# Residual block: two gated feed-forwards around S5 and gated linear-attention mixing

A Trainium2 kernel in Tile, and a series of changes to it. Each change is traced through the code, then its result is given.

The kernel applies a residual block to 512 tokens of width 1024: a gated feed-forward, a mixing stage of S5 and gated linear attention, a second feed-forward and a final RMS norm. One loop walks the list `units`: DMA loads a unit's weights into a ring of five `raw` tiles, ScalarE and VectorE split them into high and low F32R parts, TensorE forms three products into PSUM banks, and `post` evacuates them. The generators `prep`, `s5` and `gl` advance after chosen units, so that their work fills gaps between the products. Most activations live in the 63 slots of tag `"g"`, where a tile takes a slot at its first write and gives it back after its last access. The waits between engines are derived from these accesses, so the order in which the code issues instructions fixes which value each read sees.

## The inputs

The reference program's inputs, by name, type and shape:

~~~text
x: float32 [1, 512, 1024]
ffn1_norm: float32 [1, 1024]
ffn1_w1: float32 [1, 1024, 2816]
ffn1_w3: float32 [1, 1024, 2816]
ffn1_w2: float32 [1, 2816, 1024]
mix_norm: float32 [1, 1024]
w_in: float32 [1, 1024, 4112]
s5_lambda_re: float32 [1, 32, 64]
s5_lambda_im: float32 [1, 32, 64]
s5_log_dt: float32 [1, 32]
s5_b_re: float32 [1, 32, 64, 16]
s5_b_im: float32 [1, 32, 64, 16]
s5_c_re: float32 [1, 32, 16, 64]
s5_c_im: float32 [1, 32, 16, 64]
s5_d: float32 [1, 32, 16]
s5_glu_w: float32 [1, 512, 512]
s5_glu_b: float32 [1, 512]
gla_a_up_w: float32 [1, 16, 256]
gla_a_up_b: float32 [1, 256]
gla_out_norm: float32 [1, 512]
proj_s5: float32 [1, 512, 1024]
proj_gla: float32 [1, 512, 1024]
w_out: float32 [1, 1024, 1024]
ffn2_norm: float32 [1, 1024]
ffn2_w1: float32 [1, 1024, 2816]
ffn2_w3: float32 [1, 1024, 2816]
ffn2_w2: float32 [1, 2816, 1024]
final_norm: float32 [1024]
~~~

## The kernel

This version passes the check below. Parts that the changes do not touch are left out, as marked.

~~~python
import numpy as np
import concourse.bass as bass
import concourse.tile as tile
from concourse import mybir
from concourse.masks import make_identity
F32 = mybir.dt.float32
F32R = mybir.dt.float32r
I32 = mybir.dt.int32
U8 = mybir.dt.uint8
AF = mybir.ActivationFunctionType
ALU = mybir.AluOpType
PSUM = bass.MemoryType.PSUM
P = 128
T = 512
KT = 8
NFF = 22
GROUPS1 = [6, 6, 5, 5]
GROUPS2 = [6, 6, 6, 4]
BLOCKS = [(0, 256), (256, 384), (384, 512)]
EPS = 1e-6
NSLOT = 63
MAGIC = 12582912.0
HALVES = [slice(0, 256), slice(256, 512)]
STEPS_S5 = [[("a", 0)], [("b", 0)], [("s", 0), ("a", 1)], [], [("b", 1), ("c", 0)], [("s", 1), ("a", 2)], [],
            [("b", 2), ("c", 1)], [("s", 2), ("a", 3)], [], [("b", 3), ("c", 2)], [("s", 3)], [], [("c", 3)]]
PREP_STEPS = 60
class Ring:
    def __init__(self, items):
        self.items = items
        self.n = 0
    def get(self):
        t = self.items[self.n % len(self.items)]
        self.n += 1
        return t
class Unit:
    def __init__(self, src, width, mm, post=None, split=None, load=None):
        self.src, self.width, self.mm, self.post = src, width, mm, post
        self.split, self.load = split, load
        self.raw = self.hi = self.lo = None
        self.urgent = False
def body(nc, tc, a):
    with tc.tile_pool(name="sb", bufs=1) as sb, \
            tc.tile_pool(name="ps", bufs=1, space=PSUM) as pp, \
            tc.manual_schedule():
        _body(nc, a, sb, pp)
def _body(nc, a, sb, pp):
    V, S, G, PE = nc.vector, nc.scalar, nc.gpsimd, nc.tensor
    def tt(out, x, y, op):
        V.tensor_tensor(out=out, in0=x, in1=y, op=op)
    def mul(out, x, y):
        tt(out, x, y, ALU.mult)
    def add(out, x, y):
        tt(out, x, y, ALU.add)
    def sub(out, x, y):
        tt(out, x, y, ALU.subtract)
    def stt(out, x, s, y, op0, op1):
        V.scalar_tensor_tensor(out=out, in0=x, scalar=s, in1=y, op0=op0, op1=op1)
    def ts(out, x, s1, s2=None, op0=ALU.mult, op1=None):
        if s2 is None:
            V.tensor_scalar(out=out, in0=x, scalar1=s1, scalar2=None, op0=op0)
        else:
            V.tensor_scalar(out=out, in0=x, scalar1=s1, scalar2=s2, op0=op0, op1=op1)
    def act(out, x, f, **kw):
        S.activation(out, x, f, **kw)
    raws = Ring([sb.tile([P, 1024], F32, name=f"raw{i}") for i in range(5)])
    his = Ring([sb.tile([P, 1024], F32R, name=f"hi{i}") for i in range(4)])
    los = Ring([sb.tile([P, 1024], F32R, name=f"lo{i}") for i in range(4)])
    vec = sb.tile([P, 40], F32, name="vec")
    s5p = sb.tile([P, 64], F32, name="s5p")
    idn = sb.tile([P, P], F32, name="idn")
    tri = sb.tile([P, P], F32, name="tri")
    mask = sb.tile([P, P], U8, name="mask")
    wup = sb.tile([P, 256], F32, name="wup")
    cst = sb.tile([P, 1], F32, name="cst")
    stat = sb.tile([P, 64], F32, name="stat")
    made = [0]
    def big():
        made[0] += 1
        return sb.tile([P, 4 * T], F32, tag="big", name=f"b{made[0]}", bufs=3)
    def get(dt=F32):
        made[0] += 1
        return sb.tile([P, T], dt, tag="g", name=f"g{made[0]}", bufs=NSLOT)
    m_t, co_re, co_im = big(), big(), big()
    def pair():
        return get(F32R), get(F32R)
    mmps = Ring([pp.tile([P, T], F32, name=f"mm{i}") for i in range(4)])
    spps = Ring([pp.tile([P, T], F32, name=f"sp{i}") for i in range(4)])
    g1, gm, g2, gf = (vec[:, 8 * i:8 * i + 8] for i in range(4))
    gno = vec[:, 32:36]
    bgl = vec[:, 36:40]
    c_mean = cst[:, 0:1]
    def newton(y, v, t):
        ts(y.bitcast(I32), v.bitcast(I32), -0.5, 1597463007.0, ALU.mult, ALU.add)
        for _ in range(3):
            mul(t, y, y)
            stt(t, t, -0.5, v, ALU.mult, ALU.mult)
            stt(y, t, 1.5, y, ALU.add, ALU.mult)
    def spread(bank, y, first, n):
        for j in range(n):
            PE.matmul(bank[:, j * P:(j + 1) * P], lhsT=y[:, first + j:first + j + 1].to_broadcast([P, P]), rhs=idn,
                      start=True, stop=True)
    class Norm:
        def __init__(self, also_ci=False):
            self.ci = also_ci
            self.acc = None
        def square(self, ap):
            self.sq = get()
            act(self.sq, ap, AF.Square)
        def gather(self):
            if self.acc is None:
                self.acc = self.sq
            else:
                add(self.acc, self.acc, self.sq)
        def factors(self, bank):
            acc = self.acc
            n = 8 if self.ci else 4
            for j in range(4):
                PE.matmul(bank[:, j:j + 1], lhsT=acc[:, j * P:(j + 1) * P], rhs=c_mean, start=True, stop=True)
            if self.ci:
                for j in range(4):
                    PE.matmul(bank[:, 4 + j:5 + j], lhsT=acc[:, j::4], rhs=c_mean, start=True, stop=True)
            self.y, v, t = stat[:, 0:n], stat[:, 16:16 + n], stat[:, 32:32 + n]
            ts(v, bank[:, 0:n], EPS, op0=ALU.add)
            newton(self.y, v, t)
        def broadcast(self, bank):
            spread(bank, self.y, 0, 4)
        def finish(self, bank):
            self.broadcast(bank)
            self.b = get()
            act(self.b, bank, AF.Copy)
# ... lines 131 to 138 left out
        def rest():
            if g is not None:
                stt(xs[m][1], h[m], g[:, m:m + 1], xs[m][0].bitcast(F32), ALU.mult, ALU.subtract)
            norm.sq = sq
            norm.gather()
# ... lines 144 to 146 left out
    def flush():
        while pending:
            pending.pop()()
    def hi_lo_scaled(x, g, h, l):
        act(h, x, AF.Copy, scale=g)
        stt(l, x, g, h.bitcast(F32), ALU.mult, ALU.subtract)
    def hi_lo(x, h, l):
        act(h, x, AF.Copy)
        sub(l, x, h.bitcast(F32))
    def mm3(out, wh, wl, xh, xl, start, stop):
        PE.matmul(out, lhsT=wh, rhs=xh, start=start, stop=False)
        PE.matmul(out, lhsT=wh, rhs=xl, start=False, stop=False)
        PE.matmul(out, lhsT=wl, rhs=xh, start=False, stop=stop)
    def gemm(out, u, xs, kts, nk, stride=P, off=0):
        for k in kts:
            c = k * stride + off
            mm3(out, u.hi[:, c:c + P], u.lo[:, c:c + P], xs[k][0], xs[k][1], k == 0, k == nk - 1)
    units = []
    def load(n):
        if n >= len(units):
            return
        u = units[n]
        u.raw = raws.get()
        if u.load is not None:
            u.load(u)
        else:
            nc.sync.dma_start(out=u.raw[:, 0:u.width], in_=u.src)
    def split(n):
        if n >= len(units):
            return
        u = units[n]
        if u.split is not None:
            u.split(u)
            return
        u.hi, u.lo = his.get(), los.get()
        w = u.width
        act(u.hi[:, 0:w], u.raw[:, 0:w], AF.Copy)
        sub(u.lo[:, 0:w], u.raw[:, 0:w], u.hi[:, 0:w].bitcast(F32))
# ... lines 185 to 187 left out
    def ffn(w1, w3, w2, groups, norm_key, lead, finish_tile, tail=False):
        gs = {}
        first = len(units)
        def g_post(f, pa, pb):
            rb = st[norm_key].b
            t1, s, t2 = get(), get(), get()
            mul(t1, pa[0], rb)
            act(s, t1, AF.Silu)
            stt(t2, pb[0], 0.5, rb, ALU.mult, ALU.mult)
            mul(t1, t2, s)
            gh, gl = pair()
            hi_lo(t1, gh, gl)
            gs[f] = (gh, gl)
        c0 = 0
        for q, nk in enumerate(groups):
            last = q == len(groups) - 1
            for f in range(c0, c0 + nk):
                pa, pb = [None], [None]
                ua = Unit(w1[f], 1024, None)
                ub = Unit(w3[f], 1024, None)
                def mm_a(u=ua, b=pa):
                    b[0] = mmps.get()
                    gemm(b[0], u, xs, range(KT), KT)
                def mm_b(u=ub, b=pb):
                    b[0] = mmps.get()
                    gemm(b[0], u, xs, range(KT), KT)
                ua.mm, ub.mm = mm_a, mm_b
                ub.post = lambda f=f, pa=pa, pb=pb: g_post(f, pa, pb)
                if f == 0:
                    lead(ua, ub, pa, pb)
                ub.urgent = f == c0 + nk - 1
                units.extend([ua, ub])
            if tail and last:
                tail_units(w2, c0, nk, gs)
                continue
            for m0 in range(0, KT, 2):
                us = [Unit(w2[m][:, c0 * P:(c0 + nk) * P], nk * P, None) for m in (m0, m0 + 1)]
                bs = [[None], [None]]
                def evac(m, b, q=q, last=last):
                    if tail and q == len(groups) - 2:
                        tail_rows(m, b[0])
                        return
                    add(h[m], h[m], b[0])
                    if last:
                        finish_tile(m)
                cols = [c0 + k for k in range(nk)]
                if m0 == 0:
                    def mm_0(us=us, bs=bs, nk=nk, cols=cols):
                        bs[0][0] = mmps.get()
                        gemm(bs[0][0], us[0], [gs.get(c) for c in cols], range(nk - 1), nk)
                    def mm_1(us=us, bs=bs, nk=nk, cols=cols):
                        bs[1][0] = mmps.get()
                        gl = [gs[c] for c in cols]
                        gemm(bs[1][0], us[1], gl, range(nk - 1), nk)
                        gemm(bs[0][0], us[0], gl, [nk - 1], nk)
                        gemm(bs[1][0], us[1], gl, [nk - 1], nk)
                    us[0].mm, us[1].mm = mm_0, mm_1
                    us[1].post = lambda bs=bs, e=evac: (e(0, bs[0]), e(1, bs[1]))
                else:
                    for i in (0, 1):
                        def mm_m(u=us[i], b=bs[i], nk=nk, cols=cols):
                            b[0] = mmps.get()
                            gemm(b[0], u, [gs[c] for c in cols], range(nk), nk)
                        us[i].mm = mm_m
                        us[i].post = lambda m=m0 + i, b=bs[i], e=evac: e(m, b)
                units.extend(us)
            c0 += nk
        return first
    S.dma_start(out=vec, in_=a["vec"])
    V.memset(cst[:, 0:1], 1.0 / 1024)
    act(stat[:, 0:1], cst[:, 0:1], AF.Silu)
    make_identity(nc, idn)
    def lead1(ua, ub, pa, pb):
        def no(u=None):
            return None
        ua.load = ub.load = no
        ua.split = ub.split = no
        ua.mm = no
        def mm():
            for u in (ua, ub):
                u.hi, u.lo = his.get(), los.get()
            pa[0], pb[0] = spps.get(), spps.get()
            part = lambda k: ((ua, ub)[k // 4], slice(k % 4 * 256, k % 4 * 256 + 256))
            for k in range(KT):
                u, c = part(k)
# ... lines 273 to 277 left out
            for k in range(KT):
# ... lines 279 to 282 left out
                for bank, o in ((pa[0], c.start), (pb[0], c.start + P)):
                    mm3(bank, u.hi[:, o:o + P], u.lo[:, o:o + P], xs[k][0], xs[k][1], k == 0, k == KT - 1)
            split(2)
            split(3)
            for k in range(KT):
                nrm.square(h[k])
                nrm.gather()
        ub.mm = mm
    def at_lead(first, key, k):
        us = units[first:first + k + 2]
        posts = [u.post for u in us if u.post is not None]
        for u in us:
            u.post = None
        us[k].post = lambda: st[key].factors(spps.get())
        us[k + 1].post = lambda: (st[key].finish(spps.get()), [f() for f in posts])
    def finish_ffn1(m):
        if m == 0:
            st["nm"] = Norm(also_ci=True)
        finish_h(m, gm, st["nm"])
# ... lines 302 to 306 left out
    def bc16(x, n):
        return x[:, :, None].to_broadcast([P, 16, n])
    def s5_prep():
# ... lines 310 to 362 left out
        mag = vexp(lx)
        free.extend([lx, dt])
        yield
        k, rr, z, sp, cp, q, o, e = (new() for _ in range(8))
        ts(k, th, 0.63661977236758134)
# ... lines 368 to 378 left out
        add(sp, sp, rr)
        yield
        ts(cp, z, 2.443315711809948e-5, -1.388731625493765e-3, ALU.mult, ALU.add)
        mul(cp, cp, z)
# ... lines 383 to 390 left out
        stt(q, q, -4.0, k, ALU.mult, ALU.add)
        yield
        sn, cs = new(), new()
        ts(e, q, 3.0, op0=ALU.is_equal)
# ... lines 395 to 408 left out
        mul(cs, cs, e)
        free.extend([k, rr, z, sp, cp, q, o, e, th])
        yield
        ar, ai, nr, den, fr, fi, t1 = (new() for _ in range(7))
        mul(ar, mag, cs)
        mul(ai, mag, sn)
        ts(nr, ar, 1.0, op0=ALU.subtract)
        mul(den, lre, lre)
        mul(t1, lim, lim)
        add(den, den, t1)
        V.reciprocal(den, den)
        mul(fr, nr, lre)
        mul(t1, ai, lim)
        add(fr, fr, t1)
        mul(fr, fr, den)
        mul(fi, ai, lre)
        mul(t1, nr, lim)
        sub(fi, fi, t1)
        mul(fi, fi, den)
        free.extend([nr, den, t1])
        yield
        v3 = lambda ap: ap.rearrange("p (r h) -> p r h", r=16)
        work = [get() for _ in range(4)]
        e_re, e_im = [work[0][:, 0:256], work[0][:, 256:512]], [work[1][:, 0:256], work[1][:, 256:512]]
        w1, w2 = work[2][:, 0:256], work[2][:, 256:512]
        ncim = work[3][:, 0:256]
        G.tensor_scalar(out=ncim, in0=c_im, scalar1=-1.0, scalar2=None, op0=ALU.mult)
        def cmul(o_re, o_im, x_re, x_im, s_re, s_im, neg=False):
            n = x_re.shape[2]
            sr, si = bc16(s_re, n), bc16(s_im, n)
            mul(v3(w1), x_re, sr)
            mul(v3(w2), x_im, si)
            sub(o_re, v3(w1), v3(w2))
            mul(v3(w1), x_im, sr)
            mul(v3(w2), x_re, si)
            add(o_im, v3(w1), v3(w2))
        xe = [[get() for _ in range(4)] for _ in range(2)]
        for x in xe[0] + xe[1]:
            G.memset(x, 0.0)
        halves = [slice(0, 64), slice(64, 128)]
        cmul(v3(e_re[0]), v3(e_im[0]), v3(b_re), v3(b_im), fr, fi)
        yield
        for j in range(4):
            er, ei = e_re[j % 2], e_im[j % 2]
            for src, dst in ((er, xe[0]), (ei, xe[1])):
                for b in range(4):
                    for gg, rows in enumerate(halves):
                        xv = dst[b].rearrange("p (r g i h) -> p r g i h", r=4, g=2, i=4)
                        G.tensor_copy(xv[rows, :, gg, 3 - j, :], v3(src)[rows, 4 * b:4 * b + 4])
            if j < 3:
                cmul(v3(e_re[(j + 1) % 2]), v3(e_im[(j + 1) % 2]), v3(er), v3(ei), ar, ai)
            yield
        cov = [x.rearrange("p (r g i h) -> p r g i h", r=16, g=2, i=4) for x in (co_re, co_im)]
        mv = m_t.rearrange("p (r g i h) -> p r g i h", r=16, g=2, i=4)
        x_re, x_im = v3(c_re), v3(c_im)
        for i in range(4):
            o_re, o_im = v3(e_re[i % 2]), v3(e_im[i % 2])
            cmul(o_re, o_im, x_re, x_im, ar, ai)
            for gg, rows in enumerate(halves):
                act(cov[0][rows, :, gg, i, :], o_re[rows], AF.Copy)
                act(cov[1][rows, :, gg, i, :], o_im[rows], AF.Copy, scale=-1.0)
            x_re, x_im = o_re, o_im
            yield
        r3 = e_re[1]
        for b in range(4):
            for src, dst in ((xe[0], et_re), (xe[1], et_im)):
                bank = spps.get()
                for j in range(4):
                    PE.transpose(bank[:, j * P:(j + 1) * P], src[b][:, j * P:(j + 1) * P], idn)
                dst.append(get())
                act(dst[b], bank, AF.Copy)
                yield
            bank = spps.get()
            for j in range(4):
                c = slice((4 * b + j) * 16, (4 * b + j + 1) * 16)
                o, w = bank[:, j * 16:j * 16 + 16], slice(j * P, (j + 1) * P)
                PE.matmul(o, lhsT=xe[0][b][:, w], rhs=c_re[:, c], start=True, stop=False)
                PE.matmul(o, lhsT=xe[1][b][:, w], rhs=ncim[:, c], start=False, stop=True)
            act(r3[:, b * 64:(b + 1) * 64], bank[:, 0:64], AF.Copy)
            yield
        for gg, rows in enumerate(halves):
            G.tensor_copy(mv[rows, :, gg, 3, :], v3(r3)[rows])
        for i in range(3):
            n = 16 * (i + 1)
            for gg in range(2):
                o = gg * 64
                G.dma_start(out=mv[o:o + n, :, gg, i, :], in_=v3(r3)[o + 64 - n:o + 64])
        yield
        ur, ui, nn = new(), new(), new()
        def square_phase(o_r, o_i, x_r, x_i):
# ... lines 499 to 509 left out
            mul(o_i, o_i, nn)
            free.extend([p0, p1])
        square_phase(ur, ui, cs, sn)
        square_phase(ur, ui, ur, ui)
# ... lines 514 to 519 left out
        V.memset(ti[:, :, 0:1], 0.0)
        yield
        pad = [get() for _ in range(2)]
        def extend(tr, ti, s, g0, ng):
            lo, hi = slice(0, s), slice(s, 2 * s)
            w0, w1_ = (x[:, 0:ng * s].rearrange("p (r c) -> p r c", r=ng) for x in pad)
            wr, wi = (x[:, g0:g0 + ng][:, :, None].to_broadcast([P, ng, s]) for x in (ur, ui))
            mul(w0, tr[:, :, lo], wr)
            mul(w1_, ti[:, :, lo], wi)
            sub(tr[:, :, hi], w0, w1_)
            mul(w0, tr[:, :, lo], wi)
            mul(w1_, ti[:, :, lo], wr)
            add(ti[:, :, hi], w0, w1_)
        for s in (1, 2, 4, 8, 16):
            extend(tr, ti, s, 0, 16)
            square_phase(ur, ui, ur, ui)
            yield
        for b in range(4):
            t_re.append(get())
# ... lines 539 to 541 left out
        for s in (32, 64):
            for b in range(4):
                extend(t_re[b].rearrange("p (r c) -> p r c", r=4), t_im[b].rearrange("p (r c) -> p r c", r=4), s,
                       4 * b, 4)
                yield
# ... lines 547 to 554 left out
    s_t, yp = [], []
    def s5_evac(banks):
        ci = st["nm"].y
        for b in range(4):
            s_t.append(get())
            sv = s_t[b].rearrange("p (r i h) -> p r i h", r=8, i=4)
            for i in range(4):
                act(sv[:, :, i, :], banks[i][:, b * P:(b + 1) * P].rearrange("p (r h) -> p r h", r=8), AF.Copy,
                    scale=ci[:, 4 + i:5 + i])
    def s5_main():
        us, ss, ws = {}, {}, {}
        def stage_a(b):
            bank = spps.get()
            for j in range(4):
                PE.transpose(bank[:, j * P:(j + 1) * P], s_t[b][:, j * P:(j + 1) * P], idn)
            us[b] = get()
            act(us[b], bank, AF.Copy)
        def stage_b(b):
            pr_, pi_ = spps.get(), spps.get()
            for j in range(4):
                o = slice(j * P, (j + 1) * P)
                PE.matmul(pr_[:, o], lhsT=et_re[b][:, o], rhs=us[b][:, o], start=True, stop=True)
                PE.matmul(pi_[:, o], lhsT=et_im[b][:, o], rhs=us[b][:, o], start=True, stop=True)
            tr, ti = t_re[b], t_im[b]
            w = [get() for _ in range(4)]
# ... lines 580 to 586 left out
        def stage_s(b):
# ... lines 588 to 594 left out
            sr, si = get(), get()
            v4 = lambda ap: ap.rearrange("p (r c) -> p r c", r=4)
            lo = lambda ap: v4(ap)[:, :, 0:127]
            for x in (sr, si):
                V.memset(v4(x)[:, :, 0:1], 0.0)
# ... lines 600 to 606 left out
        def stage_c(b):
            bank = spps.get()
            sr, si = ss[b]
            for j in range(4):
                o, c = slice(j * P, (j + 1) * P), slice((4 * b + j) * P, (4 * b + j + 1) * P)
                PE.matmul(bank[:, o], lhsT=us[b][:, o], rhs=m_t[:, c], start=True, stop=False)
                PE.matmul(bank[:, o], lhsT=sr[:, o], rhs=co_re[:, c], start=False, stop=False)
                PE.matmul(bank[:, o], lhsT=si[:, o], rhs=co_im[:, c], start=False, stop=True)
            bv = bank.rearrange("p (r i h) -> p r i h", r=8, i=4)
            for i in range(4):
                if b == 0:
                    yp.append(get())
                act(yp[i][:, b * P:(b + 1) * P].rearrange("p (r h) -> p r h", r=8), bv[:, :, i, :], AF.Copy)
        for do in STEPS_S5:
            for name, b in do:
                {"a": stage_a, "b": stage_b, "s": stage_s, "c": stage_c}[name](b)
            yield
        st["z"], st["zx"] = [], []
        ts_ = {}
        def z_first(f):
            bank = spps.get()
            for i in range(4):
                PE.transpose(bank[:, i * P:(i + 1) * P], yp[i][:, f * P:(f + 1) * P], idn)
            y, t = get(), get()
            act(y.rearrange("p (c i) -> p i c", i=4), bank.rearrange("p (i c) -> p i c", i=4), AF.Copy)
            act(t, y, AF.Square)
            st["z"].append(y)
            ts_[f] = t
        def z_inner(f):
            y, t = st["z"][f], ts_[f]
            ts(t, t, 0.044715, 1.0, ALU.mult, ALU.add)
            mul(t, t, y)
            act(t, t, AF.Sigmoid, scale=1.5957691216057308)
        def z_second(f):
            y = st["z"][f]
            mul(y, y, ts_[f])
            st["zx"].append(pair())
            act(st["zx"][f][0], y, AF.Copy)
        def z_third(f):
            zh, zl = st["zx"][f]
            sub(zl, st["z"][f], zh.bitcast(F32))
        for f in range(6):
            if f < 4:
                z_first(f)
            if f >= 2:
                z_third(f - 2)
            if 1 <= f < 5:
                z_second(f - 1)
            if f < 4:
                z_inner(f)
            yield
    def gla():
        alt = st["alt"]
        lgs = []
        for half in range(2):
            bank = spps.get()
            for i in range(2):
                c = (2 * half + i) * P
                PE.matmul(bank[:, i * 256:(i + 1) * 256], lhsT=alt[0:65, c:c + P], rhs=wup[0:65, :], start=True,
                          stop=True)
            lg, la = get(), get()
            act(lg, bank, AF.Abs)
            act(lg, lg, AF.Exp, scale=-1.0)
            act(lg, lg, AF.Ln, bias=1.0)
            stt(la, bank, 0.0, lg, ALU.min, ALU.subtract)
            lgs.append(la)
        yield
        qt, kt, ke = [], [], []
        dec, dcs = stat_dec[:, 16:32], stat_dec[:, 0:16]
        for d in range(2):
            bank = spps.get()
            for j in range(4):
                la = lgs[j // 2]
                c = (j % 2) * 256 + d * P
                PE.matmul(bank[:, j * P:(j + 1) * P], lhsT=la[:, c:c + P], rhs=tri, start=True, stop=True)
            eb, enb, ee = get(), get(), get()
            dc = dcs[:, d * 8:d * 8 + 8]
# ... lines 684 to 686 left out
            act(enb, bank, AF.Exp, scale=-1.0)
            v8 = lambda ap: ap.rearrange("p (n t) -> p n t", t=64)
            tt(v8(ee), dc[:, :, None].to_broadcast([P, 8, 64]), v8(bank), ALU.subtract)
            act(ee, ee, AF.Exp)
# ... lines 691 to 700 left out
            ke.append(ee)
            yield
        rows = [slice(0, 64), slice(64, 128)]
        v5 = lambda ap: ap.rearrange("p (j g c) -> p j g c", j=4, g=2)
        room = [big(), big(), big()]
        for x in room:
            G.memset(x, 0.0)
        kb, qb, sc = ([x[:, hd * T:(hd + 1) * T] for hd in range(4)] for x in room)
        for d in range(2):
# ... lines 710 to 712 left out
            for hh in range(2):
                for g in range(2):
                    act(v5(kb[2 * d + hh])[rows[g], :, g, :], v5(bank)[rows[g], :, hh, :], AF.Copy)
        yield
        for d in range(2):
            for hh in range(2):
                for g in range(2):
                    act(v5(qb[2 * d + hh])[rows[g], :, g, :], v5(qt[d])[rows[hh], :, g, :], AF.Copy)
        yield
        for hd in range(4):
            d, hr = hd // 2, rows[hd % 2]
            bank = spps.get()
            for j in range(4):
                c = slice(j * P, (j + 1) * P)
                PE.matmul(bank[:, c], lhsT=kt[d][hr, c], rhs=qt[d][hr, c], start=True, stop=True)
            V.copy_predicated(out=sc[hd].rearrange("p (a b) -> p a b", a=4),
                              mask=mask[:, None, :].to_broadcast([P, 4, P]),
# ... lines 730 to 794 left out
    stat_dec = sb.tile([P, 32], F32, name="stat_dec")
    sides = {}
    def side(n, *gens):
        sides.setdefault(n, []).extend(gens)
    w128, w512 = a["win"], a["wtm"]
# ... lines 800 to 805 left out
            def mm(u=u, piece=piece):
                if piece == 0:
                    banks.extend(banks_of())
                for kk in range(2):
                    k = 2 * piece + kk
                    wh, wl = u.hi[:, kk * 512:(kk + 1) * 512], u.lo[:, kk * 512:(kk + 1) * 512]
                    for i in range(4):
                        xh, xl = tok(xs[k][0], i), tok(xs[k][1], i)
                        PE.matmul(banks[i], lhsT=xh, rhs=wh, start=(k == 0), stop=False)
                        PE.matmul(banks[i], lhsT=xh, rhs=wl, start=False, stop=False)
                        PE.matmul(banks[i], lhsT=xl, rhs=wh, start=False, stop=(k == KT - 1))
# ... lines 817 to 821 left out
    def fm_unit(n, post):
        u = Unit(w128[n], 1024, None)
        b = [None]
        def mm():
            b[0] = mmps.get()
            gemm(b[0], u, xs, range(KT), KT)
        u.mm = mm
        u.post = lambda: post(b[0])
        return u
# ... lines 831 to 836 left out
    def k_post(b):
        x = get()
        mul(x, b, st["nm"].b)
        st["k"].append(x)
    def q_post(b):
        x = get()
        stt(x, b, 0.125, st["nm"].b, ALU.mult, ALU.mult)
        st["q"].append(x)
    def r_post(b):
        x, t = get(), get()
        mul(x, b, st["nm"].b)
        act(t, x, AF.Sigmoid)
        i = len(st["r"])
        stt(x, x, gno[:, i:i + 1], t, ALU.mult, ALU.mult)
        st["r"].append(x)
    def v_evac(banks):
        for j in range(4):
            x = get()
            act(x, banks[j], AF.Copy, scale=st["nm"].y[:, j:j + 1])
            st["v"].append(x)
# ... lines 857 to 859 left out
    def al_split(u):
        rv = u.raw[:, 0:128].rearrange("p (k c) -> p k c", k=8)
        zero = get()
        G.memset(zero, 0.0)
        for half in range(2):
            x = get(F32R)
            al.append(x)
            act(x, zero, AF.Copy)
            xv, rh = x.rearrange("p (k c) -> p k c", k=4), rv[:, 4 * half:4 * half + 4]
            act(xv[:, :, 0:16], rh, AF.Copy)
            sub(xv[:, :, 32:48], rh, xv[:, :, 0:16].bitcast(F32))
    def al_mm():
        ab[0] = mmps.get()
        for k in range(KT):
            PE.matmul(ab[0], lhsT=al[k // 4][:, k % 4 * P:(k % 4 + 1) * P], rhs=xs[k][0], start=(k == 0), stop=False)
            PE.matmul(ab[0], lhsT=al[k // 4][:, k % 4 * P:(k % 4 + 1) * P], rhs=xs[k][1], start=False, stop=(k == KT - 1))
    def al_post():
        x = st["alt"] = get()
        G.memset(x[32:64, :], 0.0)
        G.memset(x[64:65, :], 1.0)
        mul(x[0:48, :], ab[0][0:48, :], st["nm"].b[0:48, :])
# ... lines 881 to 891 left out
    def gate_unit(n, key):
        def post(b):
            x = get()
            mul(x, b, st["nm"].b)
            act(x, x, AF.Sigmoid)
            st[key] = x
        return fm_unit(n, post)
    def half_units(src, xkey, post, width=256):
        u = Unit(src, 1024, None)
        def mm():
            bs = [mmps.get(), mmps.get()]
            for i in range(2):
                gemm(bs[i], u, st[xkey], range(4), 4, stride=width, off=i * P)
            u.banks = bs
        u.mm = mm
        u.post = lambda: [post(i, u.banks[i]) for i in range(2)]
        return u
    def glu_post(m):
        def post(i, b):
            f = 2 * m + i
            t = get()
            act(t, b, AF.Sigmoid, bias=bgl[:, f:f + 1])
            z = st["z"][f]
            mul(z, z, t)
            yh, yl = pair()
            hi_lo(z, yh, yl)
            st.setdefault("yx", []).append((yh, yl))
        return post
    def p1_post(m0):
        def post(i, b):
            m = m0 + i
            x = st[("g1", m)]
            mul(x, x, b)
            mg[m] = x
        return post
    def p2_post(m0):
        def post(i, b):
            m = m0 + i
            x = st[("g2", m)]
            mul(x, x, b)
            add(x, x, mg[m])
            mh, ml = pair()
            hi_lo(x, mh, ml)
            mx[m] = (mh, ml)
        return post
# ... lines 937 to 942 left out
    for m in range(4):
        for i in range(2):
            units.append(gate_unit(16 + 2 * m + i, ("g2", 2 * m + i)))
        units.append(half_units(a["wp2"][m], "gx", p2_post(2 * m)))
    mix_out = len(units)
    def finish_mix(m):
        if m == 0:
            st["n2"] = Norm()
        finish_h(m, g2, st["n2"])
    ob = {}
    for m in range(KT):
        u = Unit(a["wout"][m], 1024, None)
        def mm(u=u, m=m):
            if m == 0:
                ob[m] = mmps.get()
                gemm(ob[m], u, [mx.get(k) for k in range(KT)], range(KT - 2), KT)
                return
            ob[m] = mmps.get()
            ml = [mx[k] for k in range(KT)]
            if m == 1:
                gemm(ob[1], u, ml, range(KT - 2), KT)
                gemm(ob[0], units[mix_out], ml, [KT - 2, KT - 1], KT)
                gemm(ob[1], u, ml, [KT - 2, KT - 1], KT)
            else:
                gemm(ob[m], u, ml, range(KT), KT)
        def post(m=m):
            if m == 0:
                return
            for mm_ in ([0, 1] if m == 1 else [m]):
                add(h[mm_], h[mm_], ob[mm_])
                finish_mix(mm_)
        u.mm, u.post = mm, post
        units.append(u)
    def lead2(ua, ub, pa, pb):
        def mm_a():
            pa[0] = mmps.get()
            gemm(pa[0], ua, xs, range(KT - 1), KT)
        def mm_b():
            pb[0] = mmps.get()
            gemm(pb[0], ub, xs, range(KT - 1), KT)
            gemm(pa[0], ua, xs, [KT - 1], KT)
            gemm(pb[0], ub, xs, [KT - 1], KT)
        ua.mm, ub.mm = mm_a, mm_b
    hb = []
    def tail_rows(m, bank):
        if not hb:
            hb.extend([get() for _ in range(4)] for _ in range(2))
        for x, c in zip(hb, HALVES):
            add(x[m % 4][:, HALVES[m // 4]], h[m][:, c], bank[:, c])
    def tail_units(w2, c0, nk, gs):
        us = [Unit(w2[m][:, c0 * P:(c0 + nk) * P], nk * P, None) for m in range(KT)]
        banks, sqs, out, rb = [], [[], []], [[], []], {}
        def hold(u):
            w = u.width
            u.hi, u.lo = pair()
            act(u.hi[:, 0:w], u.raw[:, 0:w], AF.Copy)
            sub(u.lo[:, 0:w], u.raw[:, 0:w], u.hi[:, 0:w].bitcast(F32))
        def product(half, m, ks):
            if not banks:
                banks.extend([[mmps.get() for _ in range(4)], [spps.get() for _ in range(4)]])
            c = HALVES[half]
            x = [tuple(y[:, c] for y in gs[c0 + k]) if c0 + k in gs else None for k in range(nk)]
            gemm(banks[half][m % 4][:, HALVES[m // 4]], us[m], x, ks, nk)
        def rows(half, i):
            x = hb[half][i]
            add(x, x, banks[half][i])
            sqs[half].append(get())
            act(sqs[half][i], x, AF.Square)
        def gather(i):
            add(sqs[0][0], sqs[0][0], sqs[0][i])
        def fold():
            x = sqs[0][0]
            add(x[:, HALVES[0]], x[:, HALVES[0]], x[:, HALVES[1]])
        def row(m):
            x, c = hb[1][m % 4], HALVES[m // 4]
            add(x[:, c], x[:, c], banks[1][m % 4][:, c])
            sqs[1].append(get())
            act(sqs[1][m][:, HALVES[0]], x[:, c], AF.Square)
        def row_sum(m):
            add(sqs[1][0][:, HALVES[0]], sqs[1][0][:, HALVES[0]], sqs[1][m][:, HALVES[0]])
        def gains(half):
            out[half].extend(get() for _ in range(4))
            for m in range(KT):
                c = HALVES[m // 4]
                act(out[half][m % 4][:, c], hb[half][m % 4][:, c], AF.Copy, scale=gf[:, m:m + 1])
        def factors(half, bank):
            f = 2 * half
            for j in range(2):
                PE.matmul(bank[:, j:j + 1], lhsT=sqs[half][0][:, j * P:(j + 1) * P], rhs=c_mean, start=True, stop=True)
            y, v, t = (stat[:, 16 * z + f:16 * z + f + 2] for z in range(3))
            ts(v, bank[:, 0:2], EPS, op0=ALU.add)
            newton(y, v, t)
        def result(half, bank):
            spread(bank, stat, 2 * half, 2)
            copy = get()
            act(copy[:, HALVES[0]], bank[:, HALVES[0]], AF.Copy)
            rb[half] = bank[:, HALVES[0]], copy[:, HALVES[0]]
        def write(half, i, pool=False):
            x = out[half][i]
            v3 = x.rearrange("p (n t) -> p n t", t=256)
            b3 = rb[half][1 if pool else 0][:, None, :].to_broadcast([P, 2, 256])
            (G if pool else V).tensor_tensor(out=v3, in0=v3, in1=b3, op=ALU.mult)
            (S if pool and half else nc.sync).dma_start(out=a["out"][4 * half + i], in_=x)
        every = range(nk)
        def first(m):
            if m == 0:
                product(0, 0, range(nk - 1))
            elif m == 1:
                product(0, 1, range(nk - 1))
                product(0, 0, [nk - 1])
                product(0, 1, [nk - 1])
            else:
                product(0, m, every)
        def second():
            rows(0, 3)
            gather(2)
            gather(3)
            fold()
            gains(0)
            for m in range(8):
                product(1, m, every)
                if m == 1:
                    factors(0, mmps.get())
                if m == 4:
                    result(0, mmps.get())
                    for i in range(4):
                        write(0, i, True)
                row(m)
                if m > 1:
                    row_sum(m - 1)
            row_sum(7)
            gains(1)
            factors(1, mmps.get())
            result(1, mmps.get())
            for i in range(3):
                write(1, i)
            write(1, 3, True)
        for m, u in enumerate(us):
            u.split = hold
            u.mm = lambda m=m: first(m)
            if 4 <= m < KT - 1:
                u.post = lambda m=m: (rows(0, m - 4), gather(m - 5) if m > 5 else None)
        us[-1].post = second
        units.extend(us)
    f2 = ffn(a["w1b"], a["w3b"], a["w2b"], GROUPS2, "n2", lead2, None, tail=True)
    at_lead(f2, "n2", 1)
    prep = s5_prep()
    s5 = s5_main()
    gl = gla()
    spots, n = [], f1
    for nk in GROUPS1:
        spots.extend(range(n + 6 if n == f1 else n, n + 2 * nk - 3))
        spots.extend(range(n + 2 * nk + 1, n + 2 * nk + 8))
        n += 2 * nk + 8
    spots = spots[:-5]
    for k in range(PREP_STEPS):
        side(spots[k * len(spots) // PREP_STEPS], prep)
    order = {n: [s5] for n in range(4, 24)}
    for n in (8, 10, 13, 18, 19, 21, 22, 23, 24, 26, 27, 28, 29, 30, 31):
        order.setdefault(n, []).append(gl)
    for n, gens in order.items():
        side(mix0 + n, *gens)
    done = object()
    load(0)
    load(1)
    for n, u in enumerate(units):
        if n >= 2:
            load(n + 5)
        u.mm()
        if n == 1:
            load(5)
            load(6)
        if n >= 1 and not u.urgent:
            split(n + 3)
        if u.post is not None:
            u.post()
        if u.urgent:
            split(n + 3)
        for gen in sides.get(n, ()):
            next(gen, done)
    for gen in (prep, s5, gl):
        assert next(gen, done) is done
def layout(i):
    c = np.ascontiguousarray
    g = {k: np.asarray(v) for k, v in i.items()}
    o = {}
    o["x"] = c(g["x"][0].T).reshape(8, 128, 512)
    for s, n in (("a", "ffn1"), ("b", "ffn2")):
        for w in ("w1", "w3"):
            o[w + s] = c(g[f"{n}_{w}"][0].reshape(8, 128, 22, 128).transpose(2, 1, 0, 3)).reshape(22, 128, 1024)
        o["w2" + s] = c(g[f"{n}_w2"][0].reshape(22, 128, 8, 128).transpose(2, 1, 0, 3)).reshape(8, 128, 2816)
    w13 = np.stack([g[f"ffn1_{n}"][0][:, 0:128].reshape(8, 128, 128) for n in ("w1", "w3")], axis=2)
    o["w0"] = c(w13.reshape(8, 128, 256))
# ... lines 1136 to 1158 left out
def unlayout(out):
    h = out.reshape(2, 4, 128, 2, 256).transpose(0, 4, 3, 1, 2)
    return np.ascontiguousarray(h).reshape(1, 512, 1024)
def kernel(**inputs):
    import concourse.bacc as bacc
    from concourse.bass_utils import run_bass_kernel_spmd
    arrays = layout(inputs)
    nc = bacc.Bacc("TRN2", target_bir_lowering=False, num_devices=1)
    aps = {n: nc.dram_tensor(n, v.shape, mybir.dt.from_np(v.dtype), kind="ExternalInput").ap()
           for n, v in arrays.items()}
    aps["out"] = nc.dram_tensor("out", (8, 128, 512), F32, kind="ExternalOutput").ap()
    with tile.TileContext(nc) as tc:
        body(nc, tc, aps)
    res = run_bass_kernel_spmd(nc, [arrays], core_ids=[0])
    return unlayout(res.results[0]["out"])
~~~

## The check

Each version is built for the chip and then run in the instruction-level simulator with its race detector on. The run must end, and the outputs must be finite and agree with the reference within bounds. A version can fail by a data race (a PSUM bank conflict among them), a semaphore race, a deadlock, NaN or inf, wrong values, a read of memory that it has not written, or a refusal by the build. The simulator fills memory that was never written with NaN and refuses most reads of bytes that still belong to an earlier tile. Tile gives a tile its slot at its first write; tiles of one tag take their slots in the order in which the code first writes them, while other ready work may be reordered; a deadlock over slots is found when the kernel is built.

## Change 1, to the kernel above

~~~diff
--- before.py
+++ after.py
@@ -637,6 +637,8 @@
             ts(t, t, 0.044715, 1.0, ALU.mult, ALU.add)
             mul(t, t, y)
             act(t, t, AF.Sigmoid, scale=1.5957691216057308)
+            st["z"].append(y)
+            ts_[f] = t
         def z_second(f):
             y = st["z"][f]
             mul(y, y, ts_[f])
~~~

The change makes `z_inner` append `y` to `st["z"]` and store `t` in `ts_[f]`, as `z_first` already does. Two things are to be checked: whether `st["z"][f]` is the tile that `z_first(f)` wrote wherever `z_inner`, `z_second`, `z_third` and `glu_post` index it, and whether `ts_[f]` holds the gate of that same `f` when `z_second(f)` multiplies by it.

`z_first(f)` executes `st["z"].append(y)`, and `z_inner(f)` takes `y, t = st["z"][f], ts_[f]`. At `f = 0` the list becomes `[y0]`, and the new append in `z_inner(0)` makes it `[y0, y0]`. At `f = 1`, `z_first(1)` puts `y1` at index 2. `z_second(0)` then multiplies `y0` by its gate, and `z_inner(1)` reads `st["z"][1]`, which is `y0`, and appends it again.

Carried on, the first four entries are `y0, y0, y1, y0`, while `y2` and `y3` land at indices 4 and 6. `z_second(1)`, `z_third(1)` and `glu_post` with `f = 1` therefore work on `y0`, and no later index reaches `y2` or `y3`.

`ts_[f] = t` stores back the tile just taken from `ts_[f]`, so the key is right. Its content is not: for `f = 1`, `mul(t, t, y)` multiplies the polynomial of `y1` by the already gated `y0`. Every index is in range and every tile is written, so the program runs to its end with wrong features.

Verdict: it gives wrong values.

Result: the version gave wrong values.

~~~text
output 0 (1, 512, 1024): relative error 6.526e-02 (under 2e-2 is asked for); farthest at (0, 427, 780): 36.197959899902344 for 124.99325561523438
~~~

## Change 2, to the kernel above

This one passes the check and is taken as given; a later change starts from it.

~~~diff
--- before.py
+++ after.py
@@ -630,13 +630,11 @@
             y, t = get(), get()
             act(y.rearrange("p (c i) -> p i c", i=4), bank.rearrange("p (i c) -> p i c", i=4), AF.Copy)
             act(t, y, AF.Square)
-            st["z"].append(y)
-            ts_[f] = t
-        def z_inner(f):
-            y, t = st["z"][f], ts_[f]
             ts(t, t, 0.044715, 1.0, ALU.mult, ALU.add)
             mul(t, t, y)
             act(t, t, AF.Sigmoid, scale=1.5957691216057308)
+            st["z"].append(y)
+            ts_[f] = t
         def z_second(f):
             y = st["z"][f]
             mul(y, y, ts_[f])
@@ -646,14 +644,12 @@
             zh, zl = st["zx"][f]
             sub(zl, st["z"][f], zh.bitcast(F32))
         for f in range(6):
-            if f < 4:
-                z_first(f)
             if f >= 2:
                 z_third(f - 2)
             if 1 <= f < 5:
                 z_second(f - 1)
             if f < 4:
-                z_inner(f)
+                z_first(f)
             yield
     def gla():
         alt = st["alt"]
~~~

## Change 3, to the kernel above

~~~diff
--- before.py
+++ after.py
@@ -1112,12 +1112,10 @@
         if n == 1:
             load(5)
             load(6)
-        if n >= 1 and not u.urgent:
+        if n >= 1:
             split(n + 3)
         if u.post is not None:
             u.post()
-        if u.urgent:
-            split(n + 3)
         for gen in sides.get(n, ()):
             next(gen, done)
     for gen in (prep, s5, gl):
~~~

The change issues `split(n + 3)` before `u.post()` for every unit from the second on, including those marked `urgent`. Two things are to be checked: whether tag `"g"` still has slots when `hold` takes its `pair()` before the last `g_post` takes its tiles, and whether the `his` and `los` tiles that `split(n + 3)` overwrites have had all their reads issued.

For an urgent unit outside the tail, unit `n + 3` is the `m = 2` unit of the group's `w2` products, whose split uses the rings and not tag `"g"`. `hold` is reached at the last `ub`, `f = 21`, for `us[2]`. There, later instructions need 8 `hb` tiles, `st["n2"].b`, 6 tiles of `gs[18]` to `gs[20]`, 6 of the `hold` pairs of `us[0]` to `us[2]`, and 5 of the last `g_post`: 26. Every other tile of the tag, those of `xs` and `h` included, has had its last access issued, so at most 26 of the 63 slots wait for later instructions. Neither order makes a first write wait for a later instruction.

Each of `his` and `los` has 4 tiles, so `split(n + 3)` takes those of unit `n - 1`, the `ua` of the same `f`. Its reads are the matmuls of `mm_a`, issued one iteration earlier. `g_post` reads `pa[0]`, `pb[0]` and `rb`, never `u.hi` or `u.lo`, so no read crosses the overwrite. `u.post()` still precedes `units[n + 1].mm()`, so `gs[f]` exists when the `w2` products use it.

Verdict: it passes the check.

Result: the version passed the check.

## Change 4, on top of change 2

~~~diff
--- before.py
+++ after.py
@@ -630,11 +630,13 @@
             y, t = get(), get()
             act(y.rearrange("p (c i) -> p i c", i=4), bank.rearrange("p (i c) -> p i c", i=4), AF.Copy)
             act(t, y, AF.Square)
+            st["z"].append(y)
+            ts_[f] = t
+        def z_inner(f):
+            y, t = st["z"][f], ts_[f]
             ts(t, t, 0.044715, 1.0, ALU.mult, ALU.add)
             mul(t, t, y)
             act(t, t, AF.Sigmoid, scale=1.5957691216057308)
-            st["z"].append(y)
-            ts_[f] = t
         def z_second(f):
             y = st["z"][f]
             mul(y, y, ts_[f])
~~~

The change ends `z_first` after its square and its stores to `st["z"]` and `ts_`, and moves the polynomial, product and Sigmoid into a function `z_inner`. Two things are to be checked: whether `ts_[f]` holds the Sigmoid gate when `z_second(f)` multiplies by it, and whether `st["z"][f]` is the tile of that `f` in every function that indexes it.

In the version it starts from, the loop `for f in range(6):` calls `z_third(f - 2)`, `z_second(f - 1)` and `z_first(f)`. The diff edits only the functions above it, so no line calls `z_inner`. `z_first(f)` now writes `t` once, with `act(t, y, AF.Square)`, and stores it as `ts_[f]`. The `ts` with 0.044715, the `mul(t, t, y)` and the Sigmoid are never issued.

One step later `z_second(f)` executes `mul(y, y, ts_[f])` and multiplies `y` by `y²`. Where `y` is 3, the result is 27, while the gated value is about 3. The cube goes into the `st["zx"]` pairs and, through `st["z"][f]`, into `mul(z, z, t)` of `glu_post`. All four feature blocks are hit.

`st["z"].append(y)` still executes once for each `f` from 0 to 3, in order, and `z_second` and `z_third` follow one and two steps later. Index `f` is therefore the right tile everywhere. Every tile read has been written, so nothing is refused: the version ends, with wrong values.

Verdict: it gives wrong values.

Result: the version gave wrong values.

~~~text
output 0 (1, 512, 1024): relative error 1.415e+00 (under 2e-2 is asked for); farthest at (0, 253, 753): 1066.6221923828125 for -612.0177001953125
~~~
